# Finer hand-offs in the first sliced projection phase, and the closing output stage shared among the Vector, Scalar and GpSimd engines

A Trainium2 kernel in raw Bass, reviewed for correctness before it was run.

## The reference

~~~python
import jax, jax.numpy as jnp
from jax import lax
import numpy as np
D_MODEL = 2048
BATCH = 1
SEQ = 256
DEPTH = 1
DEC_BATCH = 8
DEC_SEQ = 1
PAST_LEN = 2048
PAGE_SIZE = 128
D_POOL = D_MODEL // 2
POOL_WINDOWS = (2, 4, 8, 16)
POOL_GROUPS = len(POOL_WINDOWS)
POOL_GROUP_DIM = D_POOL // POOL_GROUPS
POOL_BUF = max(POOL_WINDOWS) - 1
N_HEADS = 8
HEAD_DK = D_MODEL // 16
HEAD_DV = D_MODEL // 8
D_QK = N_HEADS * HEAD_DK
D_V = N_HEADS * HEAD_DV
CHUNK = 128
ROPE_BASE = 10000.0
EPS = 1e-6
D_IN = 2 * D_POOL + 2 * D_QK + 2 * D_V
SPLITS = (D_POOL, 2 * D_POOL, 2 * D_POOL + D_QK, 2 * D_POOL + 2 * D_QK, 2 * D_POOL + 2 * D_QK + D_V)
kernel_name = 'pool_retention_gated_hybrid_step'
def rmsnorm(x, g):
    xf = x.astype(jnp.float32)
    xf = xf * lax.rsqrt(jnp.mean(xf * xf, axis=-1, keepdims=True) + EPS)
    return xf * g.astype(jnp.float32)
def rotary(x, start):
    T = x.shape[1]
    half = HEAD_DK // 2
    inv = ROPE_BASE ** (-jnp.arange(half, dtype=jnp.float32) / half)
    pos = start + jnp.arange(T, dtype=jnp.float32)
    ang = pos[:, None] * inv[None, :]
    cos = jnp.cos(ang)[None, :, None, :]
    sin = jnp.sin(ang)[None, :, None, :]
    x1, x2 = x[..., :half], x[..., half:]
    return jnp.concatenate([x1 * cos - x2 * sin, x1 * sin + x2 * cos], axis=-1)
def pool_mixer(xa, buf, start, pool_w, pool_scale):
    B, T, _ = xa.shape
    P = POOL_BUF
    ext = jnp.concatenate([buf.astype(jnp.float32), xa.astype(jnp.float32)], axis=1)
    cs = jnp.concatenate([jnp.zeros((B, 1, D_POOL), jnp.float32), jnp.cumsum(ext, axis=1)], axis=1)
    pos = start + jnp.arange(T)
    outs = []
    for g, w in enumerate(POOL_WINDOWS):
        sl = slice(g * POOL_GROUP_DIM, (g + 1) * POOL_GROUP_DIM)
        win = cs[:, P + 1:P + 1 + T, sl] - cs[:, P + 1 - w:P + 1 - w + T, sl]
        cnt = jnp.minimum(pos + 1, w).astype(jnp.float32)[None, :, None]
        outs.append(win / cnt - ext[:, P:, sl])
    pooled = jnp.stack(outs, axis=2)
    mixed = jnp.einsum('btgc,gcd->btgd', pooled, pool_w).reshape(B, T, D_POOL) * pool_scale
    return mixed, ext[:, -POOL_BUF:]
def retention(q, k, v, S0):
    B, H, T, _ = q.shape
    C = min(CHUNK, T)
    NC = T // C
    lg = jnp.log1p(-jnp.power(2.0, -5.0 - jnp.arange(N_HEADS, dtype=jnp.float32)))
    idx = jnp.arange(C, dtype=jnp.float32)
    diff = idx[:, None] - idx[None, :]
    dmask = jnp.where(diff[None] >= 0, jnp.exp(jnp.maximum(diff, 0.0)[None] * lg[:, None, None]), 0.0)
    q_dec = jnp.exp((idx + 1.0)[None, :] * lg[:, None])[..., None]
    k_dec = jnp.exp((C - 1.0 - idx)[None, :] * lg[:, None])[..., None]
    chunk_dec = jnp.exp(C * lg)[:, None, None]
    def to_chunks(a):
        return jnp.moveaxis(a.reshape(B, H, NC, C, a.shape[-1]), 2, 0)
    def step(S, inp):
        qc, kc, vc = inp
        scores = jnp.einsum('bhld,bhmd->bhlm', qc, kc) * dmask
        o = jnp.einsum('bhlm,bhmv->bhlv', scores, vc) + jnp.einsum('bhld,bhdv->bhlv', qc * q_dec, S)
        S = chunk_dec * S + jnp.einsum('bhld,bhlv->bhdv', kc * k_dec, vc)
        return S, o
    S, o = lax.scan(step, S0, (to_chunks(q), to_chunks(k), to_chunks(v)))
    o = jnp.moveaxis(o, 0, 2).reshape(B, H, T, HEAD_DV)
    return o, S
def mixer_layer(x, c, buf, S0, start, ada_w, ada_b, g_pre, g_post, w_in, pool_w, pool_scale,
                gn_g, w_a_proj, w_b_proj, w_merge, b_merge, w_out):
    B, T, _ = x.shape
    mod = jax.nn.silu(c.astype(jnp.float32)) @ ada_w + ada_b
    shift, scale, gate = jnp.split(mod, 3, axis=-1)
    h = rmsnorm(x, g_pre) * (1.0 + scale[:, None]) + shift[:, None]
    z = h @ w_in
    a_x, a_g, q, k, v, b_g = jnp.split(z, SPLITS, axis=-1)
    y_a, new_buf = pool_mixer(a_x, buf, start, pool_w, pool_scale)
    y_a = y_a * jax.nn.silu(a_g)
    q = rotary(q.reshape(B, T, N_HEADS, HEAD_DK), start)
    k = rotary(k.reshape(B, T, N_HEADS, HEAD_DK), start) * (HEAD_DK ** -0.5)
    v = v.reshape(B, T, N_HEADS, HEAD_DV)
    o, S = retention(q.transpose(0, 2, 1, 3), k.transpose(0, 2, 1, 3), v.transpose(0, 2, 1, 3),
                     S0.astype(jnp.float32))
    o = o.transpose(0, 2, 1, 3)
    mu = jnp.mean(o, axis=-1, keepdims=True)
    var = jnp.mean(jnp.square(o - mu), axis=-1, keepdims=True)
    o = (o - mu) * lax.rsqrt(var + EPS) * gn_g
    y_b = o.reshape(B, T, D_V) * jax.nn.silu(b_g)
    ya = y_a @ w_a_proj
    yb = y_b @ w_b_proj
    gates = jax.nn.sigmoid(h @ w_merge + b_merge)
    g_a, g_b = jnp.split(gates, 2, axis=-1)
    out = rmsnorm((g_a * ya + g_b * yb) @ w_out, g_post)
    y = x.astype(jnp.float32) + gate[:, None] * out
    return y.astype(x.dtype), new_buf.astype(buf.dtype), S.astype(S0.dtype)
def setup_inputs(seed: int = 0) -> dict:
    key = jax.random.key(seed)
    ks = jax.random.split(key, 20)
    f32 = jnp.float32
    nrm = lambda k, shape, s: jax.random.normal(k, shape, f32) * s
    D = D_MODEL
    return {
        'x_prompt': nrm(ks[0], (BATCH, SEQ, D), 1.0),
        'x_sample': nrm(ks[1], (DEC_BATCH, DEC_SEQ, D), 1.0),
        'state_pool': nrm(ks[2], (DEPTH, DEC_BATCH, POOL_BUF, D_POOL), 1.0),
        'state_ret': nrm(ks[3], (DEPTH, DEC_BATCH, N_HEADS, HEAD_DK, HEAD_DV), 0.5),
        'c_prompt': nrm(ks[4], (BATCH, D), 1.0),
        'c_sample': nrm(ks[5], (DEC_BATCH, D), 1.0),
        'ada_w': nrm(ks[6], (DEPTH, D, 3 * D), 0.5 * D ** -0.5),
        'ada_b': nrm(ks[7], (DEPTH, 3 * D), 0.02),
        'g_pre': 1.0 + nrm(ks[8], (DEPTH, D), 0.02),
        'g_post': 1.0 + nrm(ks[9], (DEPTH, D), 0.02),
        'w_in': nrm(ks[10], (DEPTH, D, D_IN), D ** -0.5),
        'pool_w': nrm(ks[11], (DEPTH, POOL_GROUPS, POOL_GROUP_DIM, POOL_GROUP_DIM), POOL_GROUP_DIM ** -0.5),
        'pool_scale': 1.0 + nrm(ks[12], (DEPTH, D_POOL), 0.02),
        'gn_g': 1.0 + nrm(ks[13], (DEPTH, N_HEADS, HEAD_DV), 0.02),
        'w_a_proj': nrm(ks[14], (DEPTH, D_POOL, D), D_POOL ** -0.5),
        'w_b_proj': nrm(ks[15], (DEPTH, D_V, D), D_V ** -0.5),
        'w_merge': nrm(ks[16], (DEPTH, D, 2 * D), D ** -0.5),
        'b_merge': nrm(ks[17], (DEPTH, 2 * D), 0.02),
        'w_out': nrm(ks[18], (DEPTH, D, D), D ** -0.5),
    }
def reference(x_prompt, x_sample, state_pool, state_ret, c_prompt, c_sample, ada_w, ada_b, g_pre, g_post,
              w_in, pool_w, pool_scale, gn_g, w_a_proj, w_b_proj, w_merge, b_merge, w_out):
    xp, xs = x_prompt, x_sample
    pool_p, ret_p, pool_s, ret_s = [], [], [], []
    for l in range(DEPTH):
        params = (ada_w[l], ada_b[l], g_pre[l], g_post[l], w_in[l], pool_w[l], pool_scale[l], gn_g[l],
                  w_a_proj[l], w_b_proj[l], w_merge[l], b_merge[l], w_out[l])
        buf0 = jnp.zeros((xp.shape[0], POOL_BUF, D_POOL), state_pool.dtype)
        S00 = jnp.zeros((xp.shape[0], N_HEADS, HEAD_DK, HEAD_DV), state_ret.dtype)
        xp, bp, sp = mixer_layer(xp, c_prompt, buf0, S00, 0, *params)
        xs, bs, ss = mixer_layer(xs, c_sample, state_pool[l], state_ret[l], PAST_LEN, *params)
        pool_p.append(bp)
        ret_p.append(sp)
        pool_s.append(bs)
        ret_s.append(ss)
    new_pool_prompt = jnp.stack(pool_p, axis=0)
    new_ret_prompt = jnp.stack(ret_p, axis=0)
    new_pool_sample = jnp.stack(pool_s, axis=0)
    new_ret_sample = jnp.stack(ret_s, axis=0)
    return (xp, xs, new_pool_prompt, new_ret_prompt, new_pool_sample, new_ret_sample)
_drawn_inputs = setup_inputs
def setup_inputs(seed=0):
    import zlib
    import numpy as np
    out = dict(_drawn_inputs(seed))
    spreads = {}
    factors = {'g_post': 8.0, 'pool_scale': 8.0, 'gn_g': 8.0, 'b_merge': 8.0}
    for name, (base, spread) in spreads.items():
        noise = np.random.default_rng([zlib.crc32(name.encode()), seed]).standard_normal(out[name].shape)
        drawn = base * np.exp(spread * noise) if base else spread * noise
        out[name] = __import__('jax').numpy.asarray(drawn.astype(out[name].dtype))
    for name, factor in factors.items():
        out[name] = (out[name] * factor).astype(out[name].dtype)
    return out
~~~

## The kernel before

This version passed the check below.

Parts that the change does not touch are left out, as marked.

~~~python
import numpy as np
import concourse.bass as bass
from concourse import mybir
from contextlib import ExitStack
D_MODEL = 2048
TP = 256
TS = 8
NT = TP + TS
KT = D_MODEL // 128
NC = 1 + TS
D_POOL = D_MODEL // 2
WINDOWS = (2, 4, 8, 16)
POOL_BUF = max(WINDOWS) - 1
H = 8
DK = D_MODEL // 16
DV = D_MODEL // 8
PAST_LEN = 2048
EPS = 1e-6
UNIT = KT * 128
AW = 256
V_GPRE, V_GPOST, V_ADAB, V_BMERGE, V_PSCALE = 0, 16, 32, 80, 112
V_N = 120
HC_KD0, HC_KD1, HC_GAMMA, HC_GN = TP, TP + 1, TP + 2, TP + 3
HC_N = TP + 5
Y_BLOCKS = ((0, 0), (0, 1), (0, 2), (1, 0), (1, 1), (1, 2), (0, 3), (1, 3))
FIRST = 16
OWN = 5
OWN_IN, IN = (3, 2), (8, 8)
SLICES = 16
OWN_AT, THROUGH_AT = ((0, 1, 2), (3, 4)), ((3, 4, 5, 6, 7), (0, 1, 2, 5, 6, 7))
BY_QUARTER, HIGH_BY_QUARTER = (0, 1, 2, 3, 4), (0, 1, 2, 4)
CONSTS = (KT * NC, V_N, 128, 2 * NC)
COND_VISITS = (3, 7, 11, 14, 18, 22, 26, 29)
def through(j, b):
    return (FIRST - OWN) * (j // 2) + (IN[0] - OWN_IN[0]) * (j % 2) + b
def sliced(j):
    return through(j, IN[j % 2] - OWN_IN[j % 2])
def outs(a, c, after_ya=False):
    i = 6 * a + c
    if not isinstance(a, int):
        return i + (9 if after_ya else 1)
    return i + 1 if i < 64 else (64 + 2 * (i - 63) if i < 72 else i + 9)
def build(nc, stream, first_w, ada0, ada1, xT, x_tok, consts_in, headc, trig, cnt_in, poolw, spool,
          sret, y_tok, y_smp, npool_p, npool_s, nret_p, nret_s, v_dram, gates_dram):
    f32, f32r = mybir.dt.float32, mybir.dt.float32r
    ALU, ACT, AX = mybir.AluOpType, mybir.ActivationFunctionType, mybir.AxisListType
    ctx = ExitStack()
    with ctx:
        def sb(name, shape, dt=f32, stack=ctx):
            return stack.enter_context(nc.sbuf_tensor(name, shape, dt))
        def sem(name):
            return ctx.enter_context(nc.semaphore(name))
# ... lines 53 to 131 left out
        banks = [ctx.enter_context(nc.psum_tensor(f"bank{n}", [128, 512], f32)) for n in range(8)]
        P = banks[0:2]
        TR, TV, SC, O0, O1, ST = banks[2:8]
        const_in = sem("const_in")
        x_in = [sem(f"x_in{n}") for n in range(4)]
        hi_quarter, lo_quarter = sem("hi_quarter"), sem("lo_quarter")
        trig_in = sem("trig_in")
        raw_loaded = [sem(f"raw_loaded{s}") for s in range(3)]
        hi_ready, lo_ready = sem("hi_ready"), sem("lo_ready")
        proj_done, taken = sem("proj_done"), sem("taken")
        ada_loaded = [sem(f"ada_loaded{s}") for s in range(8)]
        ada_used, part_ready, sel_done = sem("ada_used"), sem("part_ready"), sem("sel_done")
        mod_ready, hf_ready, h_hi_ready, h_lo_ready = sem("mod_ready"), sem("hf_ready"), sem("h_hi_ready"), sem("h_lo_ready")
        c_zero, c_ready, const_ready = sem("c_zero"), sem("c_ready"), sem("const_ready")
        x_sq, x_sum, x_ms, x_std, x_rstd, xn_ready = (sem("x_sq"), sem("x_sum"), sem("x_ms"), sem("x_std"),
                                                      sem("x_rstd"), sem("xn_ready"))
        hs_mul, bias_ready = sem("hs_mul"), sem("bias_ready")
        slice_sums, sums_taken, first_done, sig_ready = (sem("slice_sums"), sem("sums_taken"), sem("first_done"),
                                                         sem("sig_ready"))
        gates_out, gates_in = sem("gates_out"), sem("gates_in")
        head_in, state_in, state_out, sp_out = sem("head_in"), sem("state_in"), sem("state_out"), sem("sp_out")
# ... lines 153 to 167 left out
            sem("yaf_ready"), sem("yahi_ready"), sem("yalo_ready"), sem("npool_ready"), sem("ppool_ready"), sem("ppool_out"))
        gate_loaded = [sem(f"gate_loaded{s}") for s in range(2)]
        gate_used, gpart_ready, gsel_done, gbias_ready, gate_ready = (
            sem("gate_used"), sem("gpart_ready"), sem("gsel_done"), sem("gbias_ready"), sem("gate_ready"))
        merge_mul, mf_ready, mhi_ready, mlo_ready = (
            sem("merge_mul"), sem("mf_ready"), sem("mhi_ready"), sem("mlo_ready"))
        out_sq, out_acc, out_gated, last_sq, out_ms, out_std, out_rstd = (
            sem("out_sq"), sem("out_acc"), sem("out_gated"), sem("last_sq"), sem("out_ms"), sem("out_std"), sem("out_rstd"))
        x_again, turned, y_scaled, y_ready, y_out = sem("x_again"), sem("turned"), sem("y_scaled"), sem("y_ready"), sem("y_out")
        ys_ready = sem("ys_ready")
        FIRST_BANK = [P[0], P[1], O1, ST, O0]
        THROUGH = [TV, SC]
        x_late = raw[:, 0:2, :]
        xs_late = raw[:, 2, 0:KT * TS].rearrange("p (k t) -> p k t", k=KT)
        Y_BANK = [TR, TV, SC, O1, ST, P[0], P[1], TR]
        block = ctx.enter_context(nc.Block())
        @block.sync
        def _(sp):
            def load(a, c):
                i = 6 * a + c
                sp.wait_ge(lo_ready, SLICES + i - 2)
                sp.dma_start(raw[:, c % 3, :], stream[i]).then_inc(raw_loaded[c % 3], 16)
            def load_slice(j):
                if j >= 3:
                    sp.wait_ge(lo_ready, j - 2)
                slot = (j + 2) % 3
                sp.dma_start(raw[:, slot, :], first_w[j]).then_inc(raw_loaded[slot], 16)
            def load_ada(p, slots):
                for s in slots:
                    u = 4 * p + s
                    if u >= 8:
                        sp.wait_ge(ada_used, u - 7)
                    sp.dma_start(ada_ring[:, u % 8, :], ada0[u]).then_inc(ada_loaded[u % 8], 16)
            sp.dma_start(consts[:, :], consts_in).then_inc(const_in, 16)
            for n in range(4):
                sp.dma_start(x_t[:, 4 * n:4 * n + 4, :], xT[:, 4 * n:4 * n + 4, :]).then_inc(x_in[n], 16)
            load_ada(0, range(4))
            load_slice(0)
            for p in range(1, 3):
                load_slice(2 * p - 1)
                load_ada(p, range(4))
                load_slice(2 * p)
            for p in range(3, 8):
                load_ada(p, (0, 1))
                load_slice(2 * p - 1)
                load_ada(p, (2, 3))
                load_slice(2 * p)
            load_slice(15)
            for c in range(3):
                load(0, c)
            sp.dma_start(trig_t[:, :, :], trig).then_inc(trig_in, 16)
            sp.dma_start(cnt_t[:, :, :], cnt_in).then_inc(trig_in, 16)
# ... lines 220 to 235 left out
            def spread_v(h):
                sp.wait_ge(v_stored, 16 * h + 16)
                sp.dma_start(v_all[:, :, :, :], v_dram.unsqueeze(0).to_broadcast([128, 128, 2, TS])).then_inc(v_spread, 16)
            v_to_dram(0)
            load(0, 8)
# ... lines 241 to 301 left out
                for s in range(2):
                    if q - 1 - s in COND_VISITS[:7]:
                        load_cond(COND_VISITS.index(q - 1 - s) + 1, s)
            for i in range(107, 120):
                load(17, i - 102)
            sp.wait_ge(lo_ready, SLICES + 120)
            sp.dma_start(x_late, x_tok).then_inc(x_again, 16)
            sp.dma_start(xs_late, xT[:, :, TP:NT]).then_inc(x_again, 16)
            for i, (c, q) in enumerate(Y_BLOCKS):
                sp.wait_ge(y_ready, i + 1)
                sp.dma_start(y_tok[:, c, 512 * q:512 * q + 512], x_late[:, c, 512 * q:512 * q + 512]).then_inc(y_out, 16)
                if i == 2:
                    sp.wait_ge(ys_ready, 1)
                    sp.dma_start(y_smp, xs_late).then_inc(y_out, 16)
            sp.wait_ge(y_out, 16 * (len(Y_BLOCKS) + 1))
        @block.tensor
        def _(pe):
            def ada_slot(s, w):
                for kk in range(2):
                    for j in range(4):
                        at = AW * (4 * kk + j)
                        mm = pe.matmul(TR[32 * j:32 * j + 32, 0:AW], cpad[:, 8 * (j % 2) + 2 * s + kk, :], w[:, at:at + AW],
                                       start=(s == 0 and kk == 0), stop=(s == 3 and kk == 1), tile_position=(0, 32 * j))
                return mm
            def gate_unit(v, w):
                for kk in range(2):
                    for j in range(4):
                        at = AW * (4 * kk + j)
# ... lines 330 to 332 left out
            def select(p):
# ... lines 334 to 337 left out
                mm.then_inc(sel_done, 1)
            def sum_up(out, wh, wl, hi, lo, ks, depth=KT):
                for k in ks:
                    cols = slice(128 * k, 128 * k + 128)
# ... lines 342 to 344 left out
                return mm
            def products(c, par, hi, lo, ks, depth=KT, m=0):
                at = m * depth * 128
                return sum_up(P[par][:, 0:NT], w_hi[:, c % 3, at:UNIT], w_lo[:, c % 2, at:UNIT], hi, lo, ks, depth)
            def project(a, c, hi, lo, depth=KT, parts=1, after_ya=False, last=None):
                i = 6 * a + c
                pe.wait_ge(lo_ready, SLICES + i + 1)
                first = outs(a, c, after_ya) - parts
                for m in range(parts):
# ... lines 354 to 369 left out
            pe.wait_ge(const_ready, 1)
            def keep_busy(times):
                for _ in range(times):
                    pe.matmul(ST[:, 0:128], ident[:, :], ident[:, :], start=True, stop=True)
            def ada_phase(p):
                if p >= 1:
                    pe.wait_ge(mod_ready, p)
                for s in range(4):
                    u = 4 * p + s
                    if u == 1:
                        pe.wait_ge(x_sum, KT // 2)
                        pe.matmul(O0[:, 0:NT], ones[:, :], osum[:, :], start=True, stop=True).then_inc(x_ms, 1)
                    pe.wait_ge(ada_loaded[u % 8], 16 * (u // 8) + 16)
                    ada_slot(s, ada_ring[:, u % 8, :]).then_inc(ada_used, 1)
                    if u in (1, 2, 3):
                        keep_busy(3 if u < 3 else 1)
            def slice_unit(j, col, out, start, stop):
                p, slot = j // 2, (j + 2) % 3
                for t in range(2):
                    k, at = 2 * p + t, 256 * col + 128 * t
                    hi, lo = w_hi[:, slot, at:at + 128], w_lo[:, j % 2, at:at + 128]
                    pe.matmul(out, hi, h_hi[:, k, :], start=(start and t == 0), stop=False)
                    pe.matmul(out, hi, h_lo[:, k, :], start=False, stop=False)
# ... lines 393 to 399 left out
            def pass_through(j, b):
                n = through(j, b)
                if b == 0 and j not in BY_QUARTER:
                    pe.wait_ge(lo_ready, j + 1)
                    pe.wait_ge(h_lo_ready, j // 2 + 1)
                if n >= 2:
                    pe.wait_ge(sums_taken, n - 1)
                slice_unit(j, THROUGH_AT[j % 2][b], THROUGH[n % 2][:, 0:NT], True, True).then_inc(slice_sums, 1)
            def quarter(j, n, between=None):
                if n == 0:
                    pe.wait_ge(h_lo_ready, j // 2 + 1)
                if n < 3:
                    pe.wait_ge(lo_quarter, 3 * BY_QUARTER.index(j) + n + 1)
                else:
                    pe.wait_ge(lo_ready, j + 1)
                for u in (2 * n, 2 * n + 1):
                    if u in OWN_AT[j % 2]:
                        own(j, OWN_AT[j % 2].index(u))
                    else:
                        pass_through(j, THROUGH_AT[j % 2].index(u))
                    if between is not None and u == 2 * n:
                        select(between)
            def even_slice(j):
                pass_through(j, 0)
                own(j, 0)
                pass_through(j, 1)
                pass_through(j, 2)
                own(j, 1)
                pass_through(j, 3)
                own(j, 2)
                pass_through(j, 4)
            def odd_slice(j, between=None):
# ... lines 432 to 434 left out
                    select(between)
                pass_through(j, 1)
                pass_through(j, 2)
                own(j, 1)
                for b in range(3, 6):
                    pass_through(j, b)
            keep_busy(16)
            ada_phase(0)
            select(0)
            keep_busy(9)
            for p in range(1, 3):
                for n in range(4):
                    quarter(2 * p - 2, n)
                quarter(2 * p - 1, 0)
                ada_phase(p)
                quarter(2 * p - 1, 1, between=p)
                quarter(2 * p - 1, 2)
                quarter(2 * p - 1, 3)
            for n in range(4):
                quarter(4, n)
            for p in range(3, 8):
                ada_phase(p)
                odd_slice(2 * p - 1, between=p)
                if p < 7:
                    even_slice(2 * p)
            even_slice(14)
            odd_slice(15)
            def a_step(h):
                pe.wait_ge(rotated, 2 * h + 2)
                pe.wait_ge(taken, 6 * h + 4)
# ... lines 465 to 477 left out
            def b_step(h):
# ... lines 479 to 491 left out
                pe.matmul(ST[:, 0:256], kd[:, 0, :], v_nat[:, 0:256], start=True, stop=False)
                pe.matmul(ST[:, 0:256], kd[:, 1, :], v_nat[:, 256:512], start=False, stop=True).then_inc(step_b, 1)
            def c_step(g):
                pe.wait_ge(s_new, 2 * g + 2)
# ... lines 496 to 543 left out
            for q in range(32):
# ... lines 545 to 555 left out
                if q in (16, 31):
                    half = q // 31
                    pe.wait_ge(gpart_ready, half + 1)
                    if half == 1:
                        pe.wait_ge(gbias_ready, 1)
# ... lines 561 to 568 left out
            for c in range(4):
                project(19, 2 + c, m_hi, m_lo)
            def sum_squares(squares, first):
                for c in range(2):
                    pe.matmul(O0[:, c:c + 1], squares[:, 128 * c:128 * c + 128], ones[:, 0:1], start=(first and c == 0),
                              stop=not first, skip_group_check=True)
                return pe.matmul(O0[:, 2:2 + TS], ones[:, :], squares[:, TP:NT], start=False, stop=not first,
                                 skip_group_check=True)
            def turn(i):
                c, q = Y_BLOCKS[i]
                for t in range(4):
                    n = 4 * q + t
                    mm = pe.transpose(Y_BANK[i][:, 128 * t:128 * t + 128], ya_out[:, n, 128 * c:128 * c + 128], ident[:, :])
                mm.then_inc(turned, 1)
            pe.wait_ge(out_acc, KT - 1)
            sum_squares(sig_b, True)
            pe.wait_ge(gate_ready, 2)
            pe.wait_ge(out_gated, 2 * KT - 2)
            turn(0)
            pe.wait_ge(last_sq, 1)
            sum_squares(m_f, False).then_inc(out_ms, 1)
            for i in range(1, 5):
                turn(i)
            pe.wait_ge(taken, 113 + KT - 2)
            turn(5)
            pe.wait_ge(out_gated, 2 * KT)
            pe.wait_ge(taken, 113 + KT - 1)
            turn(6)
            pe.wait_ge(y_ready, 1)
            turn(7)
        @block.scalar
        def _(act):
            def split(a, c, after_ya=False):
                i = 6 * a + c
                act.wait_ge(raw_loaded[c % 3], 16 * (2 * a + c // 3) + 16 + 16 * (5, 5, 6)[c % 3])
# ... lines 604 to 607 left out
                else:
                    act.wait_ge(slice_sums, sliced(SLICES - 3 + i))
                act.activation(w_hi[:, c % 3, :], raw[:, c % 3, :], ACT.Copy).then_inc(hi_ready, 1)
            def split_slice(j):
                slot = (j + 2) % 3
                act.wait_ge(raw_loaded[slot], 16 * (j // 3) + 16)
                if j >= 3:
                    act.wait_ge(slice_sums, sliced(j - 3))
                act.activation(w_hi[:, slot, :], raw[:, slot, :], ACT.Copy).then_inc(hi_ready, 1)
            def split_quarter(j, n):
                slot, cols = (j + 2) % 3, slice(512 * n, 512 * n + 512)
                if n == 0:
                    act.wait_ge(raw_loaded[slot], 16 * (j // 3) + 16)
                    if j >= 3:
                        act.wait_ge(slice_sums, sliced(j - 3))
                high = act.activation(w_hi[:, slot, cols], raw[:, slot, cols], ACT.Copy)
                if n < 3:
                    high.then_inc(hi_quarter, 1)
                else:
                    high.then_inc(hi_ready, 1)
# ... lines 628 to 630 left out
            act.wait_ge(const_ready, 2)
            act.activation(ones_r[:, :], ones[:, :], ACT.Copy).then_inc(const_ready, 1)
            for n in range(KT // 2):
                if n % 2 == 0:
                    act.wait_ge(x_in[n // 2], 16)
                if n >= 2:
                    act.wait_ge(x_sum, n - 1)
                act.activation((sq_t, bg_t)[n % 2][:, :, :], x_t[:, 2 * n:2 * n + 2, :], ACT.Square).then_inc(x_sq, 1)
            def ada_copy(p):
                act.wait_ge(ada_used, 4 * p + 4)
                if p >= 1:
                    act.wait_ge(sel_done, p)
                act.activation(part[:, :], TR[:, 0:AW], ACT.Copy).then_inc(part_ready, 1)
            def split_h(p):
                act.wait_ge(hf_ready, 4 * p + 4)
                act.activation(h_hi[:, 2 * p:2 * p + 2, :], h_f[:, :, :], ACT.Copy).then_inc(h_hi_ready, 1)
            def sigmoid(u):
                n, bias = u // 2, V_BMERGE + 16 * (u % 2) + u // 2
                if u < OWN:
                    act.wait_ge(first_done, u + 1)
                    src = FIRST_BANK[u][:, 0:NT]
                else:
                    act.wait_ge(sums_taken, through(14, u - OWN + 1))
                    src = gate_sum[:, u - OWN, :]
                act.activation(gate_sig[:, u, :], src, ACT.Sigmoid, bias=vecs[:, bias:bias + 1]).then_inc(sig_ready, 1)
            act.wait_ge(x_ms, 1)
            act.activation(rstd[:, :], O0[:, 0:NT], ACT.Sqrt, bias=eps_t[:, :], scale=1.0 / D_MODEL).then_inc(x_std, 1)
            ada_copy(0)
            split_quarter(0, 0)
            split_h(0)
            for n in range(1, 4):
                split_quarter(0, n)
            for n in range(4):
                split_quarter(1, n)
            for p in range(1, 3):
                ada_copy(p)
                split_quarter(2 * p, 0)
                split_h(p)
                for n in range(1, 4):
                    split_quarter(2 * p, n)
                split_slice(2 * p + 1)
            for p in range(3, 8):
                split_slice(2 * p)
                ada_copy(p)
                split_h(p)
                split_slice(2 * p + 1)
            split(0, 0)
            for u in range(OWN_IN[0]):
                sigmoid(u)
            split(0, 1)
            for u in range(OWN_IN[0], FIRST):
                sigmoid(u)
            split(0, 2)
            def evac_qk(h, c):
# ... lines 685 to 689 left out
                act.activation(work[0:64, 1, 0:NT], bank[64:128, 0:NT], ACT.Copy)
                act.activation(work[64:128, 1, 0:NT], bank[0:64, 0:NT], ACT.Copy).then_inc(taken, 1)
            def evac_v(h, t, bank):
                act.wait_ge(proj_done, 6 * h + t + 3)
                if not (isinstance(h, int) and h == 0):
                    act.wait_ge(step_a, h)
                    act.wait_ge(v_stored, 16 * h)
                act.activation(v_t[:, t, :], bank[:, 0:NT], ACT.Copy).then_inc(taken, 1)
            def evac_bg(h, t):
                act.wait_ge(proj_done, 6 * h + t + 5)
# ... lines 700 to 817 left out
            def merge():
                for q in range(FIRST // 2, 32):
# ... lines 820 to 828 left out
                    else:
                        act.activation(yb_out[:, :], bank, ACT.Copy).then_inc(taken, 1)
                    split(12, q + 3, after_ya=True)
                    if q in (15, 30):
                        act.wait_ge(gate_used, 8 * (q // 15))
                        act.activation(part[:, :], TR[:, 0:AW], ACT.Copy).then_inc(gpart_ready, 1)
            merge_first()
            merge()
            merge_hi(KT - 1)
            act.activation(eps_sqrt[:, :], eps_t[:, :], ACT.Sqrt)
            def out_tile(a, n, c):
                act.wait_ge(proj_done, 113 + n)
                if isinstance(a, int) and n == KT - 1:
                    act.wait_ge(mlo_ready, KT)
                    act.activation(m_f[:, :], P[c % 2][:, 0:NT], ACT.Square).then_inc(last_sq, 1)
                act.activation(ya_out[:, bass.ds(n, 1), :], P[c % 2][:, 0:NT].unsqueeze(1), ACT.Copy).then_inc(taken, 1)
                if isinstance(a, int) and 6 * a + c + 3 >= 120:
                    return
                split(a, c + 3, after_ya=True)
            with act.Fori(0, 2) as m:
                for c in range(6):
                    out_tile(17 + m, 6 * m + c, 2 + c)
            for c in range(4):
                out_tile(19, 12 + c, 2 + c)
            act.wait_ge(out_ms, 1)
            act.activation(std_t[:, :], O0[:, 0:2 + TS], ACT.Sqrt, bias=eps_t[:, :], scale=1.0 / D_MODEL).then_inc(out_std, 1)
        @block.gpsimd
        def _(pool):
            def squares(g):
                pool.wait_ge(o_ready, 2 * g + 2)
                pool.wait_ge(o_samples, g + 1)
                pool.tensor_tensor(sq_t[:, :, :], o_t[:, :, :], o_t[:, :, :], ALU.mult).then_inc(sq_ready, 1)
                pool.wait_ge(sq_ready, g + 1)
                if not (isinstance(g, int) and g == 0):
                    pool.wait_ge(step_e, g)
                pool.tensor_tensor(osum[:, :], sq_t[:, 0, :], sq_t[:, 1, :], ALU.add).then_inc(sqs_ready, 1)
            def squares_lo(g):
                pool.wait_ge(sqhi_ready, g + 1)
                pool.tensor_tensor(osum_lo[:, :], osum[:, :], osum_hi[:, :].bitcast(f32), ALU.subtract).then_inc(sqlo_ready, 1)
            squares(0)
            squares_lo(0)
# ... lines 870 to 872 left out
            def windows(g):
                pool.wait_ge(taken, 50 + 4 * g)
                if g >= 1:
                    pool.wait_ge(pooled_ready, 3 * g)
                src, steps = ext, (1, 2, 4, 8)[:g + 1]
                for n, s in enumerate(steps):
                    dst = work[:, 2 * (n % 2):2 * (n % 2) + 2, :]
                    lo = 2 * s - 1
                    if n:
                        pool.wait_ge(win_step, sum(range(1, g + 1)) + n)
                    ins = pool.tensor_tensor(dst[:, :, lo:16 + TP], src[:, :, lo:16 + TP], src[:, :, lo - s:16 + TP - s], ALU.add)
                    ins.then_inc(win_step, 1)
                    src = dst
            windows(0)
            squares(H - 1)
            squares_lo(H - 1)
            for g in range(1, 4):
                windows(g)
        @block.vector
        def _(dve):
            def split(a, c, after_ya=False, parts=None):
                i = 6 * a + c
                if parts is None or 0 in parts:
                    dve.wait_ge(hi_ready, SLICES + i + 1)
                    if not isinstance(a, int):
                        dve.wait_ge(proj_done, outs(a, c - 2, after_ya))
                    elif i >= 2:
                        dve.wait_ge(proj_done, outs(0, i - 2))
                    else:
                        dve.wait_ge(slice_sums, sliced(SLICES - 2 + i))
                hi, lo = w_hi[:, c % 3, :], w_lo[:, c % 2, :]
                if parts is None:
                    dve.tensor_tensor(lo, raw[:, c % 3, :], hi.bitcast(f32), ALU.subtract).then_inc(lo_ready, 1)
                else:
                    cols = slice(512 * parts[0], 512 * parts[-1] + 512)
                    sub = dve.tensor_tensor(lo[:, cols], raw[:, c % 3, cols], hi[:, cols].bitcast(f32), ALU.subtract)
                    if 3 in parts:
                        sub.then_inc(lo_ready, 1)
            def split_slice(j, n):
                slot = (j + 2) % 3
                if j in HIGH_BY_QUARTER and n < 3:
                    dve.wait_ge(hi_quarter, 3 * HIGH_BY_QUARTER.index(j) + n + 1)
                elif j in HIGH_BY_QUARTER or n == 0:
                    dve.wait_ge(hi_ready, j + 1)
# ... lines 917 to 920 left out
                if n == 3:
                    sub.then_inc(lo_ready, 1)
                elif j in BY_QUARTER:
                    sub.then_inc(lo_quarter, 1)
            def take_sum(j, b):
                n = through(j, b)
                acc = gate_sum[:, through(j % 2, b), :]
# ... lines 928 to 940 left out
            one_plus = vecs[:, V_ADAB + 16:V_ADAB + 32]
            dve.tensor_scalar(one_plus, one_plus, 1.0, None, ALU.add).then_inc(bias_ready, 1)
            for n in range(KT // 2):
                dve.wait_ge(x_sq, n + 1)
                pair = (sq_t, bg_t)[n % 2]
                if n == 0:
                    dve.tensor_tensor(osum[:, :], pair[:, 0, :], pair[:, 1, :], ALU.add).then_inc(x_sum, 1)
                else:
                    dve.tensor_tensor(pair[:, 0, :], pair[:, 0, :], pair[:, 1, :], ALU.add).then_inc(hs_mul, 1)
                    dve.wait_ge(hs_mul, n)
                    dve.wait_ge(x_sum, n)
                    dve.tensor_tensor(osum[:, :], osum[:, :], pair[:, 0, :], ALU.add).then_inc(x_sum, 1)
            dve.wait_ge(x_std, 1)
            dve.reciprocal(rstd[:, :], rstd[:, :]).then_inc(x_rstd, 1)
            dve.wait_ge(x_rstd, 1)
            def normalize(p):
                for k in (2 * p, 2 * p + 1):
                    dve.scalar_tensor_tensor(out=x_t[:, k, :], in0=x_t[:, k, :], scalar=vecs[:, V_GPRE + k:V_GPRE + k + 1],
                                             in1=rstd[:, :], op0=ALU.mult, op1=ALU.mult).then_inc(xn_ready, 1)
            def make_h(p):
                dve.wait_ge(sel_done, p + 1)
                if p == 0:
                    dve.wait_ge(bias_ready, 1)
                else:
                    dve.wait_ge(hf_ready, 4 * p)
                got = TR[:, AW:AW + 64].rearrange("p (t c) -> p t c", t=2)[:, :, 0:2 * NC]
                got = got.rearrange("p t (k n) -> p k t n", k=2)
                bias = vecs[:, V_ADAB:V_ADAB + 32].rearrange("p (k t) -> p k t", k=2)[:, :, 2 * p:2 * p + 2]
                dve.tensor_tensor(mods[:, :, :, :], got, bias.unsqueeze(3).to_broadcast([128, 2, 2, NC]), ALU.add).then_inc(mod_ready, 1)
                dve.wait_ge(mod_ready, p + 1)
                dve.wait_ge(xn_ready, 2 * p + 2)
                if p >= 1:
                    dve.wait_ge(h_lo_ready, p)
                    dve.wait_ge(h_hi_ready, p)
                for t in range(2):
                    dve.tensor_scalar(h_f[:, t, 0:TP], x_t[:, 2 * p + t, 0:TP], mods[:, 1, t, 0:1], mods[:, 0, t, 0:1],
                                      ALU.mult, ALU.add).then_inc(hf_ready, 1)
                dve.tensor_tensor(h_f[:, :, TP:NT], x_t[:, 2 * p:2 * p + 2, TP:NT], mods[:, 1, :, 1:NC], ALU.mult).then_inc(hf_ready, 1)
                dve.wait_ge(hf_ready, 4 * p + 3)
                dve.tensor_tensor(h_f[:, :, TP:NT], h_f[:, :, TP:NT], mods[:, 0, :, 1:NC], ALU.add).then_inc(hf_ready, 1)
            def low_h(p):
                dve.wait_ge(h_hi_ready, p + 1)
                dve.tensor_tensor(h_lo[:, 2 * p:2 * p + 2, :], h_f[:, :, :], h_hi[:, 2 * p:2 * p + 2, :].bitcast(f32),
                                  ALU.subtract).then_inc(h_lo_ready, 1)
            normalize(0)
            make_h(0)
            split_slice(0, 0)
            low_h(0)
            for n in range(1, 4):
                split_slice(0, n)
            for n in range(4):
                take_sum(0, n)
                split_slice(1, n)
            take_sum(0, 4)
            for p in range(1, 3):
                if p == 2:
                    take_sum(2, 0)
                    take_sum(2, 1)
                    split_slice(3, 0)
                    take_sum(2, 2)
                    split_slice(3, 1)
                    take_sum(2, 3)
                    take_sum(2, 4)
                    split_slice(3, 2)
                    split_slice(3, 3)
                normalize(p)
                take_sum(2 * p - 1, 0)
                take_sum(2 * p - 1, 1)
                make_h(p)
                take_sum(2 * p - 1, 2)
                low_h(p)
                take_sum(2 * p - 1, 3)
                split_slice(2 * p, 0)
                take_sum(2 * p - 1, 4)
                take_sum(2 * p - 1, 5)
                for n in range(1, 4):
                    split_slice(2 * p, n)
            for p in range(3, 8):
                for b in range(3):
                    take_sum(2 * p - 2, b)
                split_slice(2 * p - 1, 0)
                split_slice(2 * p - 1, 1)
                take_sum(2 * p - 2, 3)
                split_slice(2 * p - 1, 2)
                take_sum(2 * p - 2, 4)
                split_slice(2 * p - 1, 3)
                normalize(p)
# ... lines 1028 to 1249 left out
            merge_lo(KT - 1)
            def out_tile(a, n, c, first=False):
                dve.wait_ge(taken, 113 + n)
                tile = bass.ds(n, 1)
                o = ya_out[:, tile, :]
                if first:
                    dve.tensor_tensor(sig_b[:, :].unsqueeze(1), o, o, ALU.mult).then_inc(out_acc, 1)
                    dve.wait_ge(out_acc, 1)
                elif n < KT - 1:
                    dve.wait_ge(out_acc, n)
                    dve.tensor_tensor(sig_a[:, :].unsqueeze(1), o, o, ALU.mult).then_inc(out_sq, 1)
                    dve.wait_ge(out_sq, n)
                    dve.tensor_tensor(sig_b[:, :], sig_b[:, :], sig_a[:, :], ALU.add).then_inc(out_acc, 1)
                dve.tensor_tensor(ya_out[:, tile, 0:TP], ya_out[:, tile, 0:TP], gate_g[:, tile, 0:1].to_broadcast([128, 1, TP]),
                                  ALU.mult).then_inc(out_gated, 1)
                dve.tensor_tensor(ya_out[:, tile, TP:NT], ya_out[:, tile, TP:NT], gate_g[:, tile, 1:NC], ALU.mult).then_inc(out_gated, 1)
                if isinstance(a, int) and 6 * a + c + 2 >= 120:
                    return
# ... lines 1268 to 1276 left out
            dve.wait_ge(out_std, 1)
            dve.reciprocal(rstd_t[:, :], std_t[:, :]).then_inc(out_rstd, 1)
            dve.wait_ge(out_rstd, 1)
            dve.wait_ge(out_gated, 2 * KT)
            dve.wait_ge(x_again, 32)
            def finish(i):
                c, q = Y_BLOCKS[i]
                dve.wait_ge(turned, i + 1)
                y = x_late[:, c, 512 * q:512 * q + 512]
                dve.scalar_tensor_tensor(out=y, in0=Y_BANK[i][:, :], scalar=rstd_t[:, c:c + 1], in1=y,
                                         op0=ALU.mult, op1=ALU.add).then_inc(y_ready, 1)
            for i in range(2):
                finish(i)
            ys = ya_out[:, :, TP:NT]
            dve.tensor_tensor(ys, ys, rstd_t[:, 2:2 + TS].unsqueeze(1).to_broadcast([128, KT, TS]), ALU.mult).then_inc(y_scaled, 1)
            finish(2)
            dve.wait_ge(y_scaled, 1)
            dve.tensor_tensor(xs_late, ys, xs_late, ALU.add).then_inc(ys_ready, 1)
            for i in range(3, 8):
                finish(i)
def constants():
    f = np.float32
    m = np.arange(128)
    head = np.zeros((H, 128, TP + 3))
    for h in range(H):
        lg = np.log1p(-(2.0 ** (-5.0 - h)))
        d = np.arange(TP)[None, :] - m[:, None]
        head[h, :, 0:TP] = np.where(d >= 0, np.exp(np.maximum(d, 0) * lg), 0.0)
        head[h, :, HC_KD0] = np.exp((TP - 1 - m) * lg)
# ... lines 1306 to 1319 left out
def kernel(x_prompt, x_sample, state_pool, state_ret, c_prompt, c_sample, ada_w, ada_b, g_pre, g_post,
# ... lines 1321 to 1323 left out
    A = lambda x: np.asarray(x)
# ... lines 1325 to 1369 left out
    for name, a in ins.items():
        arrays[name] = np.ascontiguousarray(a)
        aps[name] = nc.dram_tensor(name, a.shape, mybir.dt.from_np(a.dtype), kind="ExternalInput").ap()
    for name, shape in outputs.items():
        aps[name] = nc.dram_tensor(name, shape, mybir.dt.float32, kind="ExternalOutput").ap()
    aps["v_dram"] = nc.dram_tensor("v_dram", (128, 2, TS), mybir.dt.float32, kind="Internal").ap()
    aps["gates_dram"] = nc.dram_tensor("gates_dram", (128, FIRST, NT), mybir.dt.float32, kind="Internal").ap()
# ... lines 1377 to 1385 left out
~~~

## The change

The change shortens the start of the kernel. The last conditioning weight block of phase 0 arrives as two half loads, the quarter-by-quarter schedule now covers slices 0 to 6, and the tensor engine begins each even slice's first two units as soon as the high parts of the weights and activations exist. At the tail, the sum of squares is finished before the transposes. Two of the eight output blocks are scaled on ScalarE and added on GpSimd, which also takes the sample rows, while ScalarE issues those three output DMAs.

~~~diff
--- before.py
+++ after.py
@@ -22,14 +22,15 @@
 V_N = 120
 HC_KD0, HC_KD1, HC_GAMMA, HC_GN = TP, TP + 1, TP + 2, TP + 3
 HC_N = TP + 5
 Y_BLOCKS = ((0, 0), (0, 1), (0, 2), (1, 0), (1, 1), (1, 2), (0, 3), (1, 3))
+Y_ON_POOL = (1, 3)
 FIRST = 16
 OWN = 5
 OWN_IN, IN = (3, 2), (8, 8)
 SLICES = 16
 OWN_AT, THROUGH_AT = ((0, 1, 2), (3, 4)), ((3, 4, 5, 6, 7), (0, 1, 2, 5, 6, 7))
-BY_QUARTER, HIGH_BY_QUARTER = (0, 1, 2, 3, 4), (0, 1, 2, 4)
+BY_QUARTER, HIGH_BY_QUARTER = (0, 1, 2, 3, 4, 5, 6), (0, 1, 2, 4, 6)
 CONSTS = (KT * NC, V_N, 128, 2 * NC)
 COND_VISITS = (3, 7, 11, 14, 18, 22, 26, 29)
 def through(j, b):
     return (FIRST - OWN) * (j // 2) + (IN[0] - OWN_IN[0]) * (j % 2) + b
@@ -139,8 +140,9 @@
         raw_loaded = [sem(f"raw_loaded{s}") for s in range(3)]
         hi_ready, lo_ready = sem("hi_ready"), sem("lo_ready")
         proj_done, taken = sem("proj_done"), sem("taken")
         ada_loaded = [sem(f"ada_loaded{s}") for s in range(8)]
+        ada_half = sem("ada_half")
         ada_used, part_ready, sel_done = sem("ada_used"), sem("part_ready"), sem("sel_done")
         mod_ready, hf_ready, h_hi_ready, h_lo_ready = sem("mod_ready"), sem("hf_ready"), sem("h_hi_ready"), sem("h_lo_ready")
         c_zero, c_ready, const_ready = sem("c_zero"), sem("c_ready"), sem("const_ready")
         x_sq, x_sum, x_ms, x_std, x_rstd, xn_ready = (sem("x_sq"), sem("x_sum"), sem("x_ms"), sem("x_std"),
@@ -173,13 +175,14 @@
             sem("merge_mul"), sem("mf_ready"), sem("mhi_ready"), sem("mlo_ready"))
         out_sq, out_acc, out_gated, last_sq, out_ms, out_std, out_rstd = (
             sem("out_sq"), sem("out_acc"), sem("out_gated"), sem("last_sq"), sem("out_ms"), sem("out_std"), sem("out_rstd"))
         x_again, turned, y_scaled, y_ready, y_out = sem("x_again"), sem("turned"), sem("y_scaled"), sem("y_ready"), sem("y_out")
-        ys_ready = sem("ys_ready")
+        ys_ready, yp_scaled, yp_ready = sem("ys_ready"), sem("yp_scaled"), sem("yp_ready")
         FIRST_BANK = [P[0], P[1], O1, ST, O0]
         THROUGH = [TV, SC]
         x_late = raw[:, 0:2, :]
         xs_late = raw[:, 2, 0:KT * TS].rearrange("p (k t) -> p k t", k=KT)
+        y_pool = raw[:, 2, 512:1536].rearrange("p (n c) -> p n c", n=2)
         Y_BANK = [TR, TV, SC, O1, ST, P[0], P[1], TR]
         block = ctx.enter_context(nc.Block())
         @block.sync
         def _(sp):
@@ -200,15 +203,18 @@
                     sp.dma_start(ada_ring[:, u % 8, :], ada0[u]).then_inc(ada_loaded[u % 8], 16)
             sp.dma_start(consts[:, :], consts_in).then_inc(const_in, 16)
             for n in range(4):
                 sp.dma_start(x_t[:, 4 * n:4 * n + 4, :], xT[:, 4 * n:4 * n + 4, :]).then_inc(x_in[n], 16)
-            load_ada(0, range(4))
+            load_ada(0, range(3))
+            for kk in range(2):
+                half = slice(UNIT // 2 * kk, UNIT // 2 * kk + UNIT // 2)
+                sp.dma_start(ada_ring[:, 3, half], ada0[3][:, half]).then_inc((ada_half, ada_loaded[3])[kk], 16)
             load_slice(0)
-            for p in range(1, 3):
+            for p in range(1, 4):
                 load_slice(2 * p - 1)
                 load_ada(p, range(4))
                 load_slice(2 * p)
-            for p in range(3, 8):
+            for p in range(4, 8):
                 load_ada(p, (0, 1))
                 load_slice(2 * p - 1)
                 load_ada(p, (2, 3))
                 load_slice(2 * p)
@@ -307,18 +313,16 @@
             sp.wait_ge(lo_ready, SLICES + 120)
             sp.dma_start(x_late, x_tok).then_inc(x_again, 16)
             sp.dma_start(xs_late, xT[:, :, TP:NT]).then_inc(x_again, 16)
             for i, (c, q) in enumerate(Y_BLOCKS):
-                sp.wait_ge(y_ready, i + 1)
-                sp.dma_start(y_tok[:, c, 512 * q:512 * q + 512], x_late[:, c, 512 * q:512 * q + 512]).then_inc(y_out, 16)
-                if i == 2:
-                    sp.wait_ge(ys_ready, 1)
-                    sp.dma_start(y_smp, xs_late).then_inc(y_out, 16)
+                if i not in Y_ON_POOL:
+                    sp.wait_ge(y_ready, i + 1 - sum(n < i for n in Y_ON_POOL))
+                    sp.dma_start(y_tok[:, c, 512 * q:512 * q + 512], x_late[:, c, 512 * q:512 * q + 512]).then_inc(y_out, 16)
             sp.wait_ge(y_out, 16 * (len(Y_BLOCKS) + 1))
         @block.tensor
         def _(pe):
-            def ada_slot(s, w):
-                for kk in range(2):
+            def ada_slot(s, w, ks=range(2)):
+                for kk in ks:
                     for j in range(4):
                         at = AW * (4 * kk + j)
                         mm = pe.matmul(TR[32 * j:32 * j + 32, 0:AW], cpad[:, 8 * (j % 2) + 2 * s + kk, :], w[:, at:at + AW],
                                        start=(s == 0 and kk == 0), stop=(s == 3 and kk == 1), tile_position=(0, 32 * j))
@@ -378,10 +382,16 @@
                     u = 4 * p + s
                     if u == 1:
                         pe.wait_ge(x_sum, KT // 2)
                         pe.matmul(O0[:, 0:NT], ones[:, :], osum[:, :], start=True, stop=True).then_inc(x_ms, 1)
-                    pe.wait_ge(ada_loaded[u % 8], 16 * (u // 8) + 16)
-                    ada_slot(s, ada_ring[:, u % 8, :]).then_inc(ada_used, 1)
+                    if u == 3:
+                        pe.wait_ge(ada_half, 16)
+                        ada_slot(s, ada_ring[:, 3, :], range(1))
+                        pe.wait_ge(ada_loaded[3], 16)
+                        ada_slot(s, ada_ring[:, 3, :], range(1, 2)).then_inc(ada_used, 1)
+                    else:
+                        pe.wait_ge(ada_loaded[u % 8], 16 * (u // 8) + 16)
+                        ada_slot(s, ada_ring[:, u % 8, :]).then_inc(ada_used, 1)
                     if u in (1, 2, 3):
                         keep_busy(3 if u < 3 else 1)
             def slice_unit(j, col, out, start, stop):
                 p, slot = j // 2, (j + 2) % 3
@@ -418,8 +428,26 @@
                     else:
                         pass_through(j, THROUGH_AT[j % 2].index(u))
                     if between is not None and u == 2 * n:
                         select(between)
+            def first_quarter(j):
+                p, slot = j // 2, (j + 2) % 3
+                def product(u, t, w, w_slot, h, start=False):
+                    at = 256 * OWN_AT[0][u] + 128 * t
+                    pe.matmul(FIRST_BANK[u][:, 0:NT], w[:, w_slot, at:at + 128], h[:, 2 * p + t, :], start=start, stop=False)
+                pe.wait_ge(hi_quarter, 3 * HIGH_BY_QUARTER.index(j) + 1)
+                for t in range(2):
+                    pe.wait_ge(h_hi_ready, 2 * p + t + 1)
+                    for u in range(2):
+                        product(u, t, w_hi, slot, h_hi, start=(p == 0 and t == 0))
+                pe.wait_ge(lo_quarter, 3 * BY_QUARTER.index(j) + 1)
+                for t in range(2):
+                    for u in range(2):
+                        product(u, t, w_lo, j % 2, h_hi)
+                pe.wait_ge(h_lo_ready, p + 1)
+                for t in range(2):
+                    for u in range(2):
+                        product(u, t, w_hi, slot, h_lo)
             def even_slice(j):
                 pass_through(j, 0)
                 own(j, 0)
                 pass_through(j, 1)
@@ -440,20 +468,22 @@
                     pass_through(j, b)
             keep_busy(16)
             ada_phase(0)
             select(0)
-            keep_busy(9)
-            for p in range(1, 3):
-                for n in range(4):
+            keep_busy(4)
+            for p in range(1, 4):
+                first_quarter(2 * p - 2)
+                for n in range(1, 4):
                     quarter(2 * p - 2, n)
                 quarter(2 * p - 1, 0)
                 ada_phase(p)
                 quarter(2 * p - 1, 1, between=p)
                 quarter(2 * p - 1, 2)
                 quarter(2 * p - 1, 3)
-            for n in range(4):
-                quarter(4, n)
-            for p in range(3, 8):
+            first_quarter(6)
+            for n in range(1, 4):
+                quarter(6, n)
+            for p in range(4, 8):
                 ada_phase(p)
                 odd_slice(2 * p - 1, between=p)
                 if p < 7:
                     even_slice(2 * p)
@@ -581,14 +611,13 @@
                     mm = pe.transpose(Y_BANK[i][:, 128 * t:128 * t + 128], ya_out[:, n, 128 * c:128 * c + 128], ident[:, :])
                 mm.then_inc(turned, 1)
             pe.wait_ge(out_acc, KT - 1)
             sum_squares(sig_b, True)
+            pe.wait_ge(last_sq, 1)
+            sum_squares(m_f, False).then_inc(out_ms, 1)
             pe.wait_ge(gate_ready, 2)
             pe.wait_ge(out_gated, 2 * KT - 2)
-            turn(0)
-            pe.wait_ge(last_sq, 1)
-            sum_squares(m_f, False).then_inc(out_ms, 1)
-            for i in range(1, 5):
+            for i in range(5):
                 turn(i)
             pe.wait_ge(taken, 113 + KT - 2)
             turn(5)
             pe.wait_ge(out_gated, 2 * KT)
@@ -641,10 +670,11 @@
                 if p >= 1:
                     act.wait_ge(sel_done, p)
                 act.activation(part[:, :], TR[:, 0:AW], ACT.Copy).then_inc(part_ready, 1)
             def split_h(p):
-                act.wait_ge(hf_ready, 4 * p + 4)
-                act.activation(h_hi[:, 2 * p:2 * p + 2, :], h_f[:, :, :], ACT.Copy).then_inc(h_hi_ready, 1)
+                for t in range(2):
+                    act.wait_ge(hf_ready, 4 * p + 3 + t)
+                    act.activation(h_hi[:, 2 * p + t, :], h_f[:, t, :], ACT.Copy).then_inc(h_hi_ready, 1)
             def sigmoid(u):
                 n, bias = u // 2, V_BMERGE + 16 * (u % 2) + u // 2
                 if u < OWN:
                     act.wait_ge(first_done, u + 1)
@@ -661,16 +691,16 @@
             for n in range(1, 4):
                 split_quarter(0, n)
             for n in range(4):
                 split_quarter(1, n)
-            for p in range(1, 3):
+            for p in range(1, 4):
                 ada_copy(p)
                 split_quarter(2 * p, 0)
                 split_h(p)
                 for n in range(1, 4):
                     split_quarter(2 * p, n)
                 split_slice(2 * p + 1)
-            for p in range(3, 8):
+            for p in range(4, 8):
                 split_slice(2 * p)
                 ada_copy(p)
                 split_h(p)
                 split_slice(2 * p + 1)
@@ -851,8 +881,20 @@
             for c in range(4):
                 out_tile(19, 12 + c, 2 + c)
             act.wait_ge(out_ms, 1)
             act.activation(std_t[:, :], O0[:, 0:2 + TS], ACT.Sqrt, bias=eps_t[:, :], scale=1.0 / D_MODEL).then_inc(out_std, 1)
+            act.wait_ge(out_rstd, 1)
+            act.wait_ge(lo_ready, SLICES + 120)
+            for n, i in enumerate(Y_ON_POOL):
+                act.wait_ge(turned, i + 1)
+                c = Y_BLOCKS[i][0]
+                act.activation(y_pool[:, n, :], Y_BANK[i][:, :], ACT.Copy, scale=rstd_t[:, c:c + 1]).then_inc(yp_scaled, 1)
+            for n, i in enumerate(Y_ON_POOL):
+                c, q = Y_BLOCKS[i]
+                act.wait_ge(yp_ready, n + 1)
+                act.dma_start(y_tok[:, c, 512 * q:512 * q + 512], x_late[:, c, 512 * q:512 * q + 512]).then_inc(y_out, 16)
+            act.wait_ge(ys_ready, 1)
+            act.dma_start(y_smp, xs_late).then_inc(y_out, 16)
         @block.gpsimd
         def _(pool):
             def squares(g):
                 pool.wait_ge(o_ready, 2 * g + 2)
@@ -887,8 +929,20 @@
             squares(H - 1)
             squares_lo(H - 1)
             for g in range(1, 4):
                 windows(g)
+            pool.wait_ge(out_rstd, 1)
+            pool.wait_ge(out_gated, 2 * KT)
+            ys = ya_out[:, :, TP:NT]
+            pool.tensor_tensor(ys, ys, rstd_t[:, 2:2 + TS].unsqueeze(1).to_broadcast([128, KT, TS]), ALU.mult).then_inc(y_scaled, 1)
+            pool.wait_ge(x_again, 32)
+            for n, i in enumerate(Y_ON_POOL):
+                c, q = Y_BLOCKS[i]
+                y = x_late[:, c, 512 * q:512 * q + 512]
+                pool.wait_ge(yp_scaled, n + 1)
+                pool.tensor_tensor(y, y_pool[:, n, :], y, ALU.add).then_inc(yp_ready, 1)
+            pool.wait_ge(y_scaled, 1)
+            pool.tensor_tensor(xs_late, ys, xs_late, ALU.add).then_inc(ys_ready, 1)
         @block.vector
         def _(dve):
             def split(a, c, after_ya=False, parts=None):
                 i = 6 * a + c
@@ -970,17 +1024,19 @@
                 dve.wait_ge(mod_ready, p + 1)
                 dve.wait_ge(xn_ready, 2 * p + 2)
                 if p >= 1:
                     dve.wait_ge(h_lo_ready, p)
-                    dve.wait_ge(h_hi_ready, p)
-                for t in range(2):
+                    dve.wait_ge(h_hi_ready, 2 * p)
+                def prompt(t):
                     dve.tensor_scalar(h_f[:, t, 0:TP], x_t[:, 2 * p + t, 0:TP], mods[:, 1, t, 0:1], mods[:, 0, t, 0:1],
                                       ALU.mult, ALU.add).then_inc(hf_ready, 1)
                 dve.tensor_tensor(h_f[:, :, TP:NT], x_t[:, 2 * p:2 * p + 2, TP:NT], mods[:, 1, :, 1:NC], ALU.mult).then_inc(hf_ready, 1)
-                dve.wait_ge(hf_ready, 4 * p + 3)
+                prompt(0)
+                dve.wait_ge(hf_ready, 4 * p + 1)
                 dve.tensor_tensor(h_f[:, :, TP:NT], h_f[:, :, TP:NT], mods[:, 0, :, 1:NC], ALU.add).then_inc(hf_ready, 1)
+                prompt(1)
             def low_h(p):
-                dve.wait_ge(h_hi_ready, p + 1)
+                dve.wait_ge(h_hi_ready, 2 * p + 2)
                 dve.tensor_tensor(h_lo[:, 2 * p:2 * p + 2, :], h_f[:, :, :], h_hi[:, 2 * p:2 * p + 2, :].bitcast(f32),
                                   ALU.subtract).then_inc(h_lo_ready, 1)
             normalize(0)
             make_h(0)
@@ -991,32 +1047,33 @@
             for n in range(4):
                 take_sum(0, n)
                 split_slice(1, n)
             take_sum(0, 4)
-            for p in range(1, 3):
-                if p == 2:
-                    take_sum(2, 0)
-                    take_sum(2, 1)
-                    split_slice(3, 0)
-                    take_sum(2, 2)
-                    split_slice(3, 1)
-                    take_sum(2, 3)
-                    take_sum(2, 4)
-                    split_slice(3, 2)
-                    split_slice(3, 3)
+            for p in range(1, 4):
+                if p >= 2:
+                    take_sum(2 * p - 2, 0)
+                    take_sum(2 * p - 2, 1)
+                    split_slice(2 * p - 1, 0)
+                    take_sum(2 * p - 2, 2)
+                    split_slice(2 * p - 1, 1)
+                    take_sum(2 * p - 2, 3)
+                    take_sum(2 * p - 2, 4)
+                    split_slice(2 * p - 1, 2)
+                    split_slice(2 * p - 1, 3)
                 normalize(p)
                 take_sum(2 * p - 1, 0)
                 take_sum(2 * p - 1, 1)
                 make_h(p)
                 take_sum(2 * p - 1, 2)
+                split_slice(2 * p, 0)
+                take_sum(2 * p - 1, 3)
                 low_h(p)
-                take_sum(2 * p - 1, 3)
-                split_slice(2 * p, 0)
+                split_slice(2 * p, 1)
                 take_sum(2 * p - 1, 4)
                 take_sum(2 * p - 1, 5)
-                for n in range(1, 4):
+                for n in range(2, 4):
                     split_slice(2 * p, n)
-            for p in range(3, 8):
+            for p in range(4, 8):
                 for b in range(3):
                     take_sum(2 * p - 2, b)
                 split_slice(2 * p - 1, 0)
                 split_slice(2 * p - 1, 1)
@@ -1284,17 +1341,11 @@
                 dve.wait_ge(turned, i + 1)
                 y = x_late[:, c, 512 * q:512 * q + 512]
                 dve.scalar_tensor_tensor(out=y, in0=Y_BANK[i][:, :], scalar=rstd_t[:, c:c + 1], in1=y,
                                          op0=ALU.mult, op1=ALU.add).then_inc(y_ready, 1)
-            for i in range(2):
-                finish(i)
-            ys = ya_out[:, :, TP:NT]
-            dve.tensor_tensor(ys, ys, rstd_t[:, 2:2 + TS].unsqueeze(1).to_broadcast([128, KT, TS]), ALU.mult).then_inc(y_scaled, 1)
-            finish(2)
-            dve.wait_ge(y_scaled, 1)
-            dve.tensor_tensor(xs_late, ys, xs_late, ALU.add).then_inc(ys_ready, 1)
-            for i in range(3, 8):
-                finish(i)
+            for i in range(len(Y_BLOCKS)):
+                if i not in Y_ON_POOL:
+                    finish(i)
 def constants():
     f = np.float32
     m = np.arange(128)
     head = np.zeros((H, 128, TP + 3))
~~~

## The check

The check is the build for the chip, then a run in the instruction-level simulator with its race detector on. The run must end, and the outputs must be finite and agree with the reference within bounds. The ways it can end:

A. it passes
B. a data race: two accesses to the same memory (SBUF, PSUM or DRAM) that nothing orders, a PSUM bank conflict among them
C. a semaphore race: a wait that different increments can meet, or an increment or clear that is not ordered with a wait and can change what the wait sees
D. deadlock or hang: instructions wait on each other for ever, whether the build finds the cycle, the simulator stops, or the run times out
E. NaN or inf turns up in an output or on the way
F. wrong values: finite, but they differ from the reference by more than the check allows
G. a read of memory that was never written or still holds another tile's data, or an access out of bounds
H. the build refuses the kernel: no space, an operand or instruction that the hardware rules do not allow, or a check of the builder such as low-precision accumulation
I. the chip stops the program with an error

## The review, before the run

**Tail buffers (the new cross-engine traffic).** `y_pool` is `raw[:, 2, 512:1536]` and `xs_late` is `raw[:, 2, 0:128]`, so they are disjoint. ScalarE writes `y_pool` only after `act.wait_ge(lo_ready, SLICES + 120)`, the guard SP uses before reloading `raw`. The last VectorE read of the slot is therefore over.
- ScalarE reads `Y_BANK[1]` = TV and `Y_BANK[3]` = O1 after `turned` >= 2 and 4. Only `turn(7)` reuses a bank, and that is TR, guarded by `y_ready` >= 1 from `finish(0)`, which stays on VectorE.
- `rstd_t` is read on ScalarE and GpSimd after `out_rstd`.
- GpSimd touches SBUF only. Its `ys` is columns 256..263 of `ya_out`, while the transposes read columns 0..255. The gating writes are ordered by `out_gated` >= 32, and the in-place reuse by `y_scaled`.
- GpSimd's `x_late` blocks (0,1) and (1,0) are not VectorE's. It waits for `x_again` >= 32 before both adds.

**Tail counts.** `y_ready` gets six increments. SP waits for 1, 2, 3, 4, 5, 6 at i = 0, 2, 4, 5, 6, 7. `y_out` receives 6 DMAs from SP and 3 from ScalarE, so 9 × 16 = 144, the value of the only wait. Two queues share that semaphore, but no intermediate value is waited for.

**Moved sum of squares.** `last_sq` needs only the final projection and `mlo_ready`, neither of which waits on `turn(0)`. O0 is not a transpose bank. `gate_ready` still precedes the first write to TR.

**`make_h` reorder.** `hf_ready` now counts sample multiply, prompt 0, sample add, prompt 1. The add waits 4p+1, which is the multiply. `split_h` waits 4p+3 for row 0, by when prompt 0 and the add are done, and 4p+4 for row 1. While ScalarE reads row 0, VectorE writes only row 1. `h_hi_ready` now rises by two per phase; the shown users were adapted to 2p, 2p+2 and 2p+t+1. Reuse of `mods` still waits 4p.

**`first_quarter`.** Units 0 and 1 of an even slice are both own units, so no `slice_sums` increment is lost. Columns 0..511 are exactly quarter 0. The start flag is set once per bank P[0] and P[1], at p = 0, t = 0. It waits on `hi_quarter`, `h_hi_ready`, `lo_quarter` and `h_lo_ready` before the matching operands. Its six products per unit are those of `slice_unit`, reordered.

**Quarter counts.** `hi_quarter` for j = 6 is 3·4+1 = 13, after four earlier slices with 12 increments. `lo_quarter` for j = 5 and 6 is 16 and 19, after 15 and 18. ScalarE's and VectorE's slice orders match these indices. Slices from 7 on use `lo_ready` as before.

**Deadlock, worked for p = 3.**
- `quarter(5, 0)` needs `sums_taken` >= 26, which is `take_sum(4, 3)`. VectorE reaches it after `split_slice(5, 1)`.
- `ada_copy(3)` needs `ada_used` >= 16. Those loads wait only for `ada_used` 5..8, and `load_slice(6)` for `lo_ready` >= 4.
- `split_slice(6, 0)` needs `hi_quarter` 13, issued before `split_h(3)`, and `slice_sums` 27, already met.
- `pass_through(5, 5)`, n = 32, needs `sums_taken` 31, which is `take_sum(5, 3)`. None of VectorE's waits ahead of that take depends on n = 32, so there is no cycle. p = 1 and p = 2 go the same way.

**Split ada load.** Columns 0..1023 hold kk = 0. `ada_half` covers them and `ada_loaded[3]` the rest, so u = 11 still waits for 32. `ada_used` rises once, after the second half.

**Operands.** ScalarE scale may be a per-partition pointer, and the Trainium skill's ScalarE page allows PSUM sources. `Copy` with a pointer scale is the operand form used here. Scaling before adding is the order of `finish` as well, so at most rounding could change.

**Least trust.** The doubled `h_hi_ready` deserves least, since a use in a left-out line would be met early. After it comes the pointer-scaled `Copy`.

Chances: A 0.87, B 0.04, C 0.02, D 0.03, E 0.003, F 0.01, G 0.007, H 0.015, I 0.005.

Forecast: A

## The result

The version passed the check. It also gave the right result on a Trainium2 chip.

## Why

The version passed the check and gave the right result on the chip. No run with a part left out is shown, so the reasons come from the code. Every "would have" below is not run.

**`make_h` and `split_h`.** The order on VectorE is now sample multiply, `prompt(0)`, wait, sample add, `prompt(1)`. The wait became `hf_ready, 4 * p + 1`, which the multiply alone meets. Left at `4 * p + 3`, it would stand in the code before the add and `prompt(1)`. Only two increments of the phase precede it, so VectorE would wait for its own later instructions. `split_h` reads row 0 at `4 * p + 3 + t` with t = 0, when the prompt and sample columns of row 0 are complete. `prompt(1)` may still run then, but it writes only `h_f[:, 1, 0:TP]`.

**Doubled `h_hi_ready`.** ScalarE now increments it twice a phase. `low_h` waits for `2 * p + 2`. Kept at `p + 1`, phase 0 could subtract row 1 before it was written, and in phase 1 the value 2 would already be there from phase 0. The wait `2 * p` in `make_h` is less critical: `low_h(p - 1)` on the same engine has already waited for that value.

**`first_quarter`.** For even slices `OWN_AT[0]` begins with units 0 and 1, so quarter 0 holds no through unit and `slice_sums` loses no increment. Each of the two banks gets one `start` product, at p = 0 and t = 0. The waits on `hi_quarter`, `h_hi_ready`, `lo_quarter` and `h_lo_ready` stand before the products that use those operands. A start flag repeated at t = 1 would have cleared the written bits and made that product overwrite the t = 0 product instead of adding to it.

**Quarter counts.** For j = 6 the first waits are `hi_quarter` 13 and `lo_quarter` 19, after 12 and 18 earlier increments. This holds because both engines handle the slices in rising order.

**Phase 3, in code order.** TensorE runs `quarter(5, 0)`, `ada_phase(3)`, then quarters 1 to 3. VectorE runs both remaining even takes before `split_slice(5, 2)`, then takes 5/0 and 5/1, `make_h(3)`, take 5/2, `split_slice(6, 0)`, take 5/3 and `low_h(3)`. The two through units of `quarter(5, 0)` are n = 27 and 28. They need `sums_taken` 26 and 27, so takes 4/3 and 4/4. `select(3)` follows n = 29, which needs take 5/0, ahead of `make_h(3)`. The last unit, n = 32, needs take 5/3, ahead of `low_h(3)`. None of these waits points back, given that each take increments once.

**Tail.** Six `y_ready` increments meet waits 1 to 6 through `i + 1 - sum(n < i for n in Y_ON_POOL)`. With plain `i + 1`, SP would wait for 7 at i = 6, a value that six increments do not reach. `y_out` gets nine DMAs and one wait for 144. Bank TR serves blocks 0 and 7; TensorE waits `y_ready, 1` before `turn(7)`, and block 0 stays on VectorE. Had block 0 gone to ScalarE, that wait would no longer have covered the reader of TR. `y_pool` columns 512 to 1535 lie beyond `xs_late`, and ScalarE waits `lo_ready, SLICES + 120` before it writes them. GpSimd reads the ScalarE copy in SBUF and never PSUM.

**Not settled.** Most of `take_sum`, all of `own` and part of `split_slice` lie in lines left out, so the increments of the first two and some waits of `take_sum` and `split_slice` are inferred. No run shows which waits are necessary, or what time the change saves.

## On a chip

A simulator pass is no proof for the chip; here a chip run also came out right, which speaks for that run only. The Trainium skill's DMA page says intermediate values of a completion semaphore do not tell which bytes have landed, and the code waits on `y_out` only for the full 144, although two queues feed it.

## The review in hindsight

The forecast was right. The deciding steps were the numeric deadlock trace for p = 3 and the separate recount of `hf_ready`, `y_ready` and `y_out` against their new waits. The doubled `h_hi_ready` was rightly named as the place of least trust, and each shown use was matched to the new count.

There is one small flaw. The review says "`quarter(5, 0)` needs `sums_taken` >= 26, which is `take_sum(4, 3)`". That is only the first of its two through units. The second, n = 28, needs 27, which is `take_sum(4, 4)`. That take also stands before `split_slice(5, 2)`, so the conclusion is unchanged. "p = 1 and p = 2 go the same way" was asserted without numbers, although p = 1 skips the block under `if p >= 2`.

## What to carry to other kernels

When an instruction is split in two or moved, recount every wait on its semaphore: those on the consumer, and those on the same engine that now precede an increment they used to follow. When some outputs move to another engine, recount the remaining waits, and check that a wait guarding the reuse of a bank still names the engine that reads it. When a finer schedule is extended to more trips, trace one new trip with numbers for every unit in it, not only the first.
